# A change to a kernel

A Trainium2 kernel in raw Bass for eight cores. Each change is traced through the code before it is run; then its result is given, and at the end why.

## The inputs

From the reference program:

~~~python
D_MODEL = 1024
BATCH = 8
SEQ = 8192
DEPTH = 1
HG_HEADS = 4
HG_DK = 128
HG_DV = 128
HG_WIDTH = HG_HEADS * HG_DK
HG_VWIDTH = HG_HEADS * HG_DV
HG_CHUNK = 32
ATT_HEADS = 8
ATT_KV_HEADS = 2
ATT_GROUP = ATT_HEADS // ATT_KV_HEADS
ATT_HD = 64
ATT_WIDTH = ATT_HEADS * ATT_HD
ATT_KV_WIDTH = ATT_KV_HEADS * ATT_HD
WINDOW = 128
D_FF = 2816
CONV_W = 3
EPS = 1e-6
HG_Q0 = 0
HG_F0 = HG_Q0 + HG_WIDTH
HG_I0 = HG_F0 + HG_WIDTH
HG_G0 = HG_I0 + HG_VWIDTH
AT_Q0 = HG_G0 + HG_VWIDTH
AT_K0 = AT_Q0 + ATT_WIDTH
AT_V0 = AT_K0 + ATT_KV_WIDTH
GATE_A0 = AT_V0 + ATT_KV_WIDTH
GATE_B0 = GATE_A0 + D_MODEL
IN_COLS = GATE_B0 + D_MODEL
kernel_name = "hgrn2_swa_sink_gated_hybrid"
def setup_inputs(seed: int = 0) -> dict:
    key = jax.random.key(seed)
    ks = jax.random.split(key, 16)
    nrm = lambda k, shape, fan_in: jax.random.normal(k, shape, jnp.float32) * fan_in ** -0.5
    return {
        "x": jax.random.normal(ks[0], (BATCH, SEQ, D_MODEL), jnp.float32),
        "norm1_g": 1.0 + 0.02 * jax.random.normal(ks[1], (DEPTH, D_MODEL), jnp.float32),
        "w_in": nrm(ks[2], (DEPTH, D_MODEL, IN_COLS), D_MODEL),
        "hgrn_lb_logits": 0.1 * jax.random.normal(ks[3], (DEPTH + 1, HG_WIDTH), jnp.float32),
        "hgrn_out_g": 1.0 + 0.02 * jax.random.normal(ks[4], (DEPTH, HG_DV), jnp.float32),
        "q_norm_g": 1.0 + 0.02 * jax.random.normal(ks[5], (DEPTH, ATT_HD), jnp.float32),
        "k_norm_g": 1.0 + 0.02 * jax.random.normal(ks[6], (DEPTH, ATT_HD), jnp.float32),
        "attn_sinks": 0.5 * jax.random.normal(ks[7], (DEPTH, ATT_HEADS), jnp.float32),
        "w_branch_a": nrm(ks[8], (DEPTH, HG_VWIDTH, D_MODEL), HG_VWIDTH),
        "w_branch_b": nrm(ks[9], (DEPTH, ATT_WIDTH, D_MODEL), ATT_WIDTH),
        "w_out": nrm(ks[10], (DEPTH, D_MODEL, D_MODEL), D_MODEL),
        "norm2_g": 1.0 + 0.02 * jax.random.normal(ks[11], (DEPTH, D_MODEL), jnp.float32),
        "w_up": nrm(ks[12], (DEPTH, D_MODEL, 2 * D_FF), D_MODEL),
        "conv_w": nrm(ks[13], (DEPTH, CONV_W, D_FF), CONV_W),
        "conv_b": 0.02 * jax.random.normal(ks[14], (DEPTH, D_FF), jnp.float32),
        "w_down": nrm(ks[15], (DEPTH, D_FF, D_MODEL), D_FF),
    }
~~~

## The kernel

This version passes the check below. Parts that the changes do not touch are left out, as marked.

~~~python
from contextlib import ExitStack
import numpy as np
import ml_dtypes
import concourse.bass as bass
import concourse.mybir as mybir
from concourse.bass_utils import run_bass_kernel_spmd
F32 = mybir.dt.float32
BF16 = mybir.dt.bfloat16
AF = mybir.ActivationFunctionType
ALU = mybir.AluOpType
AX = mybir.AxisListType
N_CORES = 8
D = 1024
SEQ = 8192
T = 512
NB = T // 128
DFF = 2816
NFC = DFF // 128
EPS = 1e-6
MM = 0.2158
LEAD, SLACK, X1_FROM, XR_AT = 20.0, 10.0, 17, 3
DUE = ((0.0, 0.0), (0.2, 0.0), (2.4, 0.667), (3.2, 1.0))
HOLD, PATIENCE = 5.0, 0.8
BIAS_FIRST = -20.0
NORM_AT, MLP_AT, F_AFTER = (3, 4, 5, 6), (16, 18, 20, 21), ("aq", 2, 0)
BIAS = dict(w=-5.0, kt=-3.0, ot=-6.0, hT=-3.0, h2T=-3.0, ws=3.0, ys=3.0, x1s=1.0, sT=-1.0, osq=-1.0, eexp=-0.5, Rb=-0.5, sadd=-0.5, sdec=-0.5)
N_XT, N_W, N_XS, N_FA, N_BA, N_EF = 8, 9, 4, 8, 16, 3
CAP_A, CAP_F, CAP_FIRST = 5, 4, 8
DN_FROM = 34
HG_Q0, HG_F0, HG_I0, HG_G0, AT_Q0, AT_K0, GA0, GB0 = 0, 512, 1024, 1536, 2048, 2560, 2816, 3840
def _host_consts():
    c = {}
    bf = ml_dtypes.bfloat16
    c["ident"] = np.eye(128, dtype=np.float32).astype(bf)
    s = np.arange(128)[:, None]
    t = np.arange(128)[None, :]
    c["mask_st"] = (s <= t).astype(np.float32)
    blk = np.zeros((128, 128), dtype=np.float32)
    blk[:64, :64] = 1.0
    blk[64:, 64:] = 1.0
    c["blk64"] = blk.astype(bf)
    sm = np.ones((128, T), dtype=np.float32)
    sm[:, 0::128] = 0.0
    c["scanmask"] = sm.astype(bf)
    dm = np.zeros((128, 2, 2, 4, 128), dtype=np.float64)
    for kv in range(2):
        for g in range(4):
            hh = kv * 4 + g
            slope = 2.0 ** (-8.0 * (hh + 1) / 8.0)
            d_cur = (t - s).astype(np.float64)
            d_prev = d_cur + 128.0
            dm[:, kv, 1, g, :] = np.where(d_cur >= 0, -slope * d_cur, -30000.0)
            dm[:, kv, 0, g, :] = np.where(d_prev < 128, -slope * d_prev, -30000.0)
    c["dm"] = dm.astype(np.float32).astype(bf)
    return c
def _pieces():
    ps = []
    def add(kind, name, loads, perm=None):
        ps.append(dict(kind=kind, name=name, loads=loads, perm=perm))
    for nm, c0 in (("f", HG_F0), ("q", HG_Q0)):
        for j in range(2):
            add("A", (nm, j), [("w_in", 0, c0 + j * 256, 8, 0, 256)])
    for j in range(2):
        add("A", ("aq", j), [("w_in", 0, AT_Q0 + j * 128, 8, 0, 128), ("w_in", 0, AT_Q0 + 256 + j * 128, 8, 128, 128)], "q")
    add("A", ("akv", 0), [("w_in", 0, AT_K0, 8, 0, 256)])
    for j in range(2):
        add("A", ("i", j), [("w_in", j * 512, HG_I0, 4, 0, 512)])
    for j in range(2):
        add("A", ("g", j), [("w_in", 0, HG_G0 + j * 256, 8, 0, 256)])
    for j in range(8):
        add("A", ("gab", j), [("w_in", 0, GA0 + j * 128, 8, 0, 128), ("w_in", 0, GB0 + j * 128, 8, 128, 128)])
    for j in range(4):
        add("A", ("wab", j), [("w_a", 0, j * 256, 4, 0, 256), ("w_b", 0, j * 256, 4, 0, 256)])
    for hf in range(2):
        for j in range(2):
            add("A", ("wo", hf * 2 + j), [("w_out", j * 512, hf * 512, 4, 0, 512)])
# ... lines 77 to 105 left out
CF = dict(g1=(0, 8), g2=(8, 8), lbl=(16, 8), og=(24, 1), qg=(25, 1), kg=(26, 1), sink=(27, 4), gqrow=(32, 64), gkrow=(96, 64),
          cw=(160, 66), cb=(226, 22))
CFN = 248
CB = dict(ident=(0, 128), blk64=(128, 128), scan=(256, 512))
CBN = 768
class Ring:
    def __init__(self, n):
        self.free = [(i, None) for i in range(n)]
        self.slot = {}
        self.before = {}
        self.asking = []
    def take(self, key):
        i, held = self.free.pop(0)
        self.slot[key] = i
        self.before[key] = held
    def give(self, key):
        self.free.append((self.slot[key], key))
class Plan:
    LONG = dict(nsq=1.04, fsq=1.04, trc=.48, f_tanh=.48, q_tanh=.48, g_tanh=.48, ga_tanh=.48, gb_tanh=.48, lg=.52, exn=.52, exp=.52,
# ... lines 125 to 130 left out
    MOVE = dict(xn=1.65, xm=1.65, xr=1.65, x1=1.65, x1s=1.65, ys=1.65, hT=1.9, h2T=1.9, kt=1.0, ot=1.0, w=1.65, ws=1.65, wc=3.7)
    TABLES = dict(f_tanh=(0, 2), q_tanh=(0, 2), g_tanh=(0, 2), ga_tanh=(0, 2), gb_tanh=(0, 2), gelu=(2,), lg=(1,), aqln=(1,), rdln=(1,),
                  exn=(0, 1), exp=(0, 1), gdec=(0, 1), aqexp=(0, 1), eexp=(0, 1), rdexp=(0, 1))
    def __init__(self, ntile):
# ... lines 135 to 144 left out
        self.xs = Ring(N_XS)
        self.xt = Ring(N_XT)
        self.w = Ring(N_W)
        self.held = {"A": 0, "F": 0}
# ... lines 149 to 152 left out
    def later(self, when, what, *args):
        self.events.append((when, self.tick, what, args))
        self.tick += 1
        i = len(self.events) - 1
        while i and self.events[(i - 1) // 2] > self.events[i]:
            j = (i - 1) // 2
            self.events[i], self.events[j] = self.events[j], self.events[i]
            i = j
# ... lines 161 to 174 left out
    def go(self, chain):
        for ask in chain:
            kind = ask[0]
            if kind == "done":
                if ask[1] in self.fin:
                    continue
                self.await_.setdefault(ask[1], []).append(chain)
            elif kind == "slots":
                ring, keys = ask[1], ask[2:]
                if not ring.asking and len(ring.free) >= len(keys):
                    for k in keys:
                        ring.take(k)
                    continue
                ring.asking.append((keys, chain))
            elif kind == "room":
                self.queueing[ask[1]] = chain
            elif kind == "at":
                self.later(max(self.now, ask[1]), "go", chain)
            else:
                eng, key = ask
                self.queue[eng].append((self.now + (BIAS_FIRST if key[0] == "xn" and key[1] < 2 else BIAS.get(key[0], 0.0)), self.tick, key, chain, self.now))
                self.tick += 1
                self.idle.add(eng)
            return
    def give(self, ring, key):
        if ring is self.fa and ring.slot[key] >= N_FA and ("g", 1, 0) in self.end:
            return
        ring.give(key)
        if ring is self.fa and ("g", 1, 0) in self.end:
            ring.free = [f for f in ring.free if f[0] < N_FA]
        while ring.asking and len(ring.free) >= len(ring.asking[0][0]):
            keys, chain = ring.asking.pop(0)
            for k in keys:
                ring.take(k)
            self.later(self.now, "go", chain)
    def finish(self, key, chain):
        self.fin[key] = self.now
        for c in self.await_.pop(key, ()):
            self.go(c)
        if chain is not None:
            self.go(chain)
    def pick(self, eng):
# ... lines 217 to 221 left out
            def rank(e):
                t = self.TABLES.get(e[2][0])
                return e[0] + (0.0 if t is None or self.table in t else HOLD), e[1]
# ... lines 225 to 241 left out
        if eng == "dma":
            if key[0] != "wc":
                self.order["sp"].append(key)
            self.later(self.now + long + 2.2, "finish", key, chain)
        else:
            self.order[eng].append(key)
            if key[0] == "wc":
                self.later(self.now + long, "go", chain)
            else:
                self.later(self.now + long + 0.16, "finish", key, chain)
        self.later(self.now + long, "poke", eng)
    def cost(self, u):
        k = u[0]
        if k in ("f", "q", "aq", "k", "i", "g", "ga", "gb", "wo", "G", "V"):
            return 8 * MM
        if k == "v":
            return 32 * 0.0558
        if k in ("aqn", "kn", "N"):
            return MM
        if k == "sc":
            return 0.28
        if k in ("S", "U", "tr"):
            return 4 * 0.0558
        if k == "O":
            return 8 * 0.0558
        if k in ("av", "wa", "wb"):
            return 4 * MM
        if k == "dn":
            return min(8, NFC - 8 * u[3]) * 0.1092
        return 2.0
    def block(self, t, b, fill):
        fill = list(fill)
        n = max(1, len(fill) // 4)
        part = [fill[i * n:(i + 1) * n] for i in range(3)] + [fill[3 * n:]]
        out = []
        if t * NB + b > 0:
            out += [("sc", t, b, 0)]
        out += [("sc", t, b, 1)] + part[0] + [("S", t, b), ("U", t, b)] + part[1] + [("O", t, b)] + part[2]
        if b > 0:
            out += [("av", t, b - 1)]
        return out + part[3]
    def a_units(self, t):
        u = []
        if t < 2:
            for b in range(NB):
                u += ([("wu", 0, b)] if t == 0 else []) + [("tr", t, b, 0), ("tr", t, b, 1)]
        u += [("f", t, h) for h in range(4)] + [("q", t, h) for h in range(4)]
        for j in range(4):
            u.append(("aq", t, j))
            if j:
                u.append(("aqn", t, j - 1))
        u += [("k", t), ("aqn", t, 3), ("v", t), ("kn", t)]
        u += [("i", t, b) for b in range(4)] + [("g", t, h) for h in range(4)]
        fill = [(g, t, j) for j in range(8) for g in ("ga", "gb")]
        if t == 1:
            u += fill
            fill = []
        for b in range(NB):
            u += self.block(t, b, fill[3 * b:3 * b + 3])
        u += [("av", t, 3)] + fill[12:]
        for dc in range(8):
            u.append(("wa", t, dc))
            if dc > 1:
                u.append(("wb", t, dc - 2))
        u += [("wb", t, 6), ("wb", t, 7)]
        return u + [("wo", t, b, hf) for hf in range(2) for b in range(NB)]
    def f_units(self, t):
        u = []
        for c in range(NFC):
            u.append(("G", t, c))
            if c:
                u.append(("V", t, c - 1))
        u.append(("V", t, NFC - 1))
        return u + [("dn", t, q, j, b) for q in range(4) for j in range(3) for b in range(NB)]
    def needs(self, u):
        k, t = u[0], u[1]
        if k == "tr":
            return [("nmul", t, u[2])]
        if k in ("f", "q", "aq", "k", "v", "i", "g", "ga", "gb"):
            return [("trc", t, b, hf) for b in range(NB) for hf in range(2)] if t < 2 else [("hT", t, b) for b in range(NB)]
        if k == "aqn":
            return [("aqsq", t, u[2])]
        if k == "kn":
            return [("aqsq", t, 4)]
        if k == "sc":
            return [("aqmul", t, j) for j in range(4)] + ([("aqmul", t, 4)] if u[2] + u[3] else [("kncp", t)])
        if k == "S":
            return [("kd", t, h) for h in range(4)] + [("qs2", t, h) for h in range(4)]
        if k == "U":
            return [("kt", t, u[2]), ("icopy", t, u[2])]
        if k == "O":
            return [("sT", t, u[2]), ("Rb", t, u[2])]
        if k == "av":
            return [("eexp", t, u[2], kb, kv) for kb in ((1,) if t * NB + u[2] == 0 else (0, 1)) for kv in range(2)] + [("vcopy", t, 1)] + ([("vtcp", t)] if t and u[2] == 0 else [])
        if k == "wa":
            return [("gmix", t, b) for b in range(NB)]
        if k == "wb":
            return [("avmul", t, b, 1) for b in range(NB)]
        if k == "wo":
            return [("mxs", t, dc) for dc in range(8)]
        if k in ("G", "V"):
            return [("h2T", t, b) for b in range(NB)]
        if k == "dn":
            return [("fv", t, c) for c in range(8 * u[3], min(NFC, 8 * u[3] + 8))]
        return []
    def fills(self, u):
        return u[0] != "dn" or (u[3] == 0 and u[4] % 2 == 0)
    def ready(self, u):
        return (not self.fills(u) or len(self.bank.free) >= len(self.banks_of(u))) and all(k in self.fin for k in self.load_of.get(u, ())) \
            and all(n in self.fin for n in self.needs(u))
    def due(self, x):
        for (a0, f0), (a1, f1) in zip(DUE, DUE[1:]):
            if x < a1:
                return f0 + (x - a0) / (a1 - a0) * (f1 - f0)
        return DUE[-1][1] + x - DUE[-1][0]
    def choose(self):
# ... lines 358 to 366 left out
        if len(self.streams) == 2:
            late = self.spent[0] - LEAD - self.spent[1]
        else:
            late = self.due(self.spent[0] / self.full[0]) * self.full[1] - self.spent[1]
        rank = []
        for i, s in enumerate((one, two)):
            if s and self.ready(s[0]):
                ahead = late if i == 0 else -late
                if ahead < SLACK or not (two if i == 0 else one):
                    rank.append((ahead, i))
        if not rank:
            return None
# ... lines 379 to 382 left out
    def run_pe(self):
        while self.free["pe"] <= self.now + 1e-9 and self.streams:
# ... lines 385 to 387 left out
            if self.now > self.free["pe"] + 0.05:
                self.lost.append((round(self.free["pe"], 2), round(self.now - self.free["pe"], 2), u))
            if self.fills(u):
                for bk in self.banks_of(u):
                    self.bank.take(bk)
            self.order["pe"].append(u)
            self.start[u] = self.now
            self.free["pe"] = self.end[u] = self.now + self.cost(u)
            self.later(self.end[u] + 0.17, "unit", u)
            self.later(self.end[u], "poke", "pe")
    def run(self):
# ... lines 399 to 401 left out
        self.queue = {e: [] for e in ("act", "dve", "pool", "dma")}
# ... lines 403 to 409 left out
        if n > 1:
            for i in range(4):
                self.xt.take(("own", i))
        for t in range(min(2, n)):
            for b in range(NB):
# ... lines 415 to 418 left out
        while self.events:
# ... lines 420 to 428 left out
            self.run_pe()
        assert not self.streams, (self.now, [s[0] for s in self.streams[0] if s], [(n, r.asking[0][0]) for n, r in (("fa", self.fa), ("ba", self.ba), ("xt", self.xt), ("xs", self.xs), ("ef", self.ef)) if r.asking], [(u, [k for k in self.needs(u) if k not in self.fin]) for u in [s[0] for s in self.streams[0] if s]])
    def unit(self, u):
        self.finish(u, None)
        for key in self.load_of.get(u, ()):
            self.uses[key] -= 1
            if self.uses[key] == 0:
                self.last_use[key] = u
                self.go(self.drop(key))
        self.go(self.after(u))
    def weights(self):
# ... lines 440 to 443 left out
        self.uses = {}
        self.first = {"A": [], "F": []}
        def use(t, name, u):
            if (name, t) not in self.uses:
                self.first["F" if name[0] in ("up", "dn") else "A"].append((name, t))
                self.uses[name, t] = 0
            self.load_of.setdefault(u, []).append((name, t))
            self.uses[name, t] += 1
        for t in range(self.ntile):
            k = 0 if t < 2 else t
            for u in self.a_units(t):
# ... lines 455 to 462 left out
                elif nm in ("ga", "gb"):
                    use(k, ("gab", u[2]), u)
                elif nm in ("wa", "wb"):
                    use(k, ("wab", u[2] // 2), u)
                elif nm == "wo":
# ... lines 468 to 471 left out
    def keep(self, name):
        return 1 if name[0] == "dn" and self.pidx[name] - 27 >= DN_FROM else 0
    def fetch(self, kind):
        if kind == "F":
            yield "done", F_AFTER
        for key in self.first[kind]:
            while self.held[kind] >= (CAP_F if kind == "F" else CAP_FIRST if key[1] < 3 else CAP_A):
                yield "room", kind
            self.held[kind] += 1
            yield "slots", self.w, key
            self.go(self.bring(*key))
            if key[1] <= self.keep(key[0]):
                yield "done", ("issued",) + key
    def bring(self, name, t):
        if t <= self.keep(name):
            yield "done", ("xn", 0, 1)
            yield "pool", ("wc", name, t)
            self.finish(("issued", name, t), None)
            yield "dma", ("wc", name, t)
            self.finish((name, t), None)
            if t == self.keep(name):
                yield "dma", ("ws", name, t)
        else:
            yield "dma", ("w", name, t)
            self.finish((name, t), None)
    def drop(self, key):
        if key[1] == self.keep(key[0]):
            yield "done", ("ws",) + key
        self.give(self.w, key)
        kind = "F" if key[0][0] in ("up", "dn") else "A"
        self.held[kind] -= 1
        if kind in self.queueing:
            self.go(self.queueing.pop(kind))
    def norm_rows(self, t, b):
        yield "slots", self.xt, ("xn", t, b)
        yield "slots", self.xs, ("xa", t, b)
        yield "dma", ("xn", t, b)
# ... lines 509 to 513 left out
        yield "dve", ("nmul", t, b)
        self.give(self.xt, ("xn", t, b))
        if t >= 2:
            yield "done", ("gb", 0 if t == 2 else t - 1, 7)
            yield "dma", ("hT", t, b)
            self.give(self.xs, ("xa", t, b))
    def mlp_rows(self, t, b):
        yield "done", ("x1s", t, b)
        yield "slots", self.xt, ("xm", t, b)
        yield "slots", self.xs, ("xf", t, b)
        yield "dma", ("xm", t, b)
# ... lines 525 to 527 left out
        yield "dve", ("fmul", t, b)
        self.give(self.xt, ("xm", t, b))
        if t > 0:
            yield "done", ("V", t - 1, NFC - 1)
# ... lines 532 to 535 left out
    def rows(self, kind, t, b):
        yield "slots", self.xt, (kind, t, b)
        yield "dma", (kind, t, b)
    def decay(self, t, h):
# ... lines 540 to 552 left out
        yield "dve", ("gsm", t, h)
        yield "act", ("exn", t, h)
        self.go(self.queries(t, h))
        yield "act", ("exp", t, h)
        if t > 1:
            yield "done", ("U", 0 if t == 2 else t - 1, 3)
        yield "dve", ("kd", t, h)
        self.give(self.fa, ("lg", t, h))
        self.give(self.fa, ("kf", t, h))
        if all(("kd", t, i) in self.fin for i in range(4)):
            yield "act", ("gdec", t)
            for b in range(NB):
                self.go(self.turn(t, b))
            if t > 0:
                yield "done", ("sadd", t - 1, 3)
            self.go(self.state(t, 0))
    def queries(self, t, h):
        yield "done", ("q_mul", t, h)
        yield "dve", ("qs2", t, h)
        self.give(self.fa, ("cm", t, h))
    def turn(self, t, b):
        yield "slots", self.ba, ("kt", t, b)
        yield "dma", ("kt", t, b)
    def state(self, t, b):
        yield "dve", ("sdec", t, b)
        yield "slots", self.ba, ("Rb", t, b)
        yield "act", ("Rb", t, b)
    def scores(self, t, b, kb, kv):
        key = (t, b, kb, kv)
        yield "slots", self.fa, ("ef",) + key
        yield "dve", ("efadd",) + key
        self.give(self.bank, ("sc", t, b, kb, kv))
        yield "slots", self.ba, ("ep",) + key
        yield "act", ("eexp",) + key
        self.give(self.fa, ("ef",) + key)
    def copy_on(self, kind, t):
        if t < self.ntile:
            if t == 2:
                yield "done", ("sc", 0, 1, 0) if kind == "kncp" else ("av", 0, 0)
            elif t > 2:
                yield "done", ("sc", t - 2, 0, 0) if kind == "kncp" else ("av", t - 2, 0)
            yield "pool", (kind, t)
    def after(self, u):
        k, t = u[0], u[1]
        fa, ba, bank = self.fa, self.ba, self.bank
        first_mlp = (0, 0) if self.ntile == 1 else (1, 0)
        if k == "tr":
            b, hf = u[2:]
            if hf == 1:
                self.give(self.xs, ("xa", t, b))
            yield "act", ("trc", t, b, hf)
            self.give(bank, u)
        elif k == "f":
            h = u[2]
            yield "slots", fa, ("kf", t, h)
            yield "act", ("f_tanh", t, h)
            self.give(bank, u)
            self.go(self.decay(t, h))
            yield "dve", ("f_aff", t, h)
        elif k == "q":
            h = u[2]
            if t > 1:
                yield "done", ("O", 0 if t == 2 else t - 1, 3)
            yield "slots", fa, ("th", t, h)
            yield "act", ("q_tanh", t, h)
            yield "dve", ("q_mul", t, h)
            self.give(bank, u)
            self.give(fa, ("th", t, h))
        elif k in ("aq", "k"):
            j = u[2] if k == "aq" else 4
            yield "slots", ba, ("aqsq", t, j)
            yield "act", ("aqsq", t, j)
        elif k in ("aqn", "kn"):
            j = u[2] if k == "aqn" else 4
            self.give(ba, ("aqsq", t, j))
            yield "slots", fa, ("aqln", t, j)
            yield "act", ("aqln", t, j)
            self.give(bank, u)
            yield "act", ("aqexp", t, j)
            yield "dve", ("aqmul", t, j)
            self.give(bank, ("aq", t, j) if j < 4 else ("k", t))
            self.give(fa, ("aqln", t, j))
            if j == 4:
                self.go(self.copy_on("kncp", t + 1))
        elif k == "v":
            yield "act", ("vcopy", t, 0)
            yield "act", ("vcopy", t, 1)
            self.give(bank, u)
            self.go(self.copy_on("vtcp", t + 1))
        elif k == "i":
            yield "act", ("icopy", t, u[2])
# ... lines 644 to 651 left out
        elif k in ("ga", "gb"):
            yield "act", (k + "_tanh", t, u[2])
            self.give(bank, u)
            if k == "ga" and t != 1 and u[2] in NORM_AT:
                s = 2 if t == 0 else t + 1
                if s < self.ntile:
                    self.go(self.norm_rows(s, NORM_AT.index(u[2])))
        elif k == "sc":
            b, kb = u[2:]
            for kv in range(2):
                self.go(self.scores(t, b, kb, kv))
        elif k == "av":
            b = u[2]
            for kb in ((1,) if t * NB + b == 0 else (0, 1)):
# ... lines 666 to 672 left out
            for kv in range(2):
                yield "dve", ("avmul", t, b, kv)
                self.give(bank, u + (kv,))
            self.give(fa, ("rd", t, b))
        elif k == "S":
            b = u[2]
            yield "slots", ba, ("sT", t, b)
            yield "dve", ("sT", t, b)
            self.give(bank, u)
        elif k == "U":
            b = u[2]
            self.give(ba, ("kt", t, b))
            yield "done", ("Rb", t, b)
            yield "dve", ("sadd", t, b)
            self.give(bank, u)
            if b + 1 < NB:
                self.go(self.state(t, b + 1))
        elif k == "O":
            b = u[2]
            self.give(ba, ("sT", t, b))
            self.give(ba, ("Rb", t, b))
            yield "slots", fa, ("nl", t, b)
            yield "act", ("osq", t, b)
            yield "dve", ("ored", t, b)
            self.give(fa, ("nl", t, b))
            yield "dve", ("oeps", t, b)
            yield "pool", ("opow", t, b)
            yield "slots", ba, ("on", t, b), ("ot", t, b)
            yield "dve", ("omul", t, b)
            self.give(bank, u)
            yield "dma", ("ot", t, b)
            self.give(ba, ("on", t, b))
            for h in range(4):
                yield "done", ("g_mul", t, h)
            yield "dve", ("gmix", t, b)
            self.give(ba, ("ot", t, b))
        elif k == "wa":
            yield "done", ("ga_tanh", t, u[2])
            yield "dve", ("mxa", t, u[2])
            self.give(bank, u)
        elif k == "wb":
            dc = u[2]
            yield "done", ("gb_tanh", t, dc)
            yield "dve", ("mxb", t, dc)
            self.give(bank, u)
            if t == 1 and dc == 7:
                for i in range(4):
                    self.give(self.xt, ("own", i))
            if dc == XR_AT:
                for b in range(NB):
                    self.go(self.rows("xr", t, b))
            yield "done", ("mxa", t, dc)
            yield "pool", ("mxs", t, dc)
        elif k == "wo":
            b, hf = u[2:]
            yield "done", ("xr", t, b)
            yield "dve", ("res", t, b, hf)
            self.give(bank, u)
            if hf == 1:
                yield "dma", ("x1s", t, b)
                self.give(self.xt, ("xr", t, b))
                if t == 0:
                    self.go(self.mlp_rows(0, b))
        elif k == "G":
            c = u[2]
            yield "slots", self.ef, (t, c)
            self.go(self.halo_in(t, c))
            yield "act", ("fid", t, c)
            yield "done", ("hin", t, c)
            yield "dve", ("fs1", t, c)
            self.go(self.halo_out(t, c))
            yield "dve", ("fs2", t, c)
            self.give(bank, u)
            yield "act", ("gelu", t, c)
        elif k == "V":
            c = u[2]
            yield "done", ("gelu", t, c)
            yield "dve", ("fv", t, c)
            self.give(bank, u)
            if X1_FROM <= c < X1_FROM + NB:
                self.go(self.rows("x1", t, c - X1_FROM))
            if c in MLP_AT and t + 1 < self.ntile:
                self.go(self.mlp_rows(t + 1, MLP_AT.index(c)))
            yield "done", ("hout", t, c)
            self.give(self.ef, (t, c))
        elif k == "dn" and u[3] == 2 and u[4] % 2:
            q = u[2]
            for b in (u[4] - 1, u[4]):
                yield "done", ("x1", t, b)
                yield "dve", ("yadd", t, q, b)
                if q == 3:
                    self.go(self.out(t, b))
            self.give(bank, self.banks_of(u)[0])
    def out(self, t, b):
        yield "dma", ("ys", t, b)
        self.give(self.xt, ("x1", t, b))
    def halo_in(self, t, c):
        if t > 0:
            yield "done", ("hout", t - 1, c)
        yield "pool", ("hin", t, c)
    def halo_out(self, t, c):
        yield "pool", ("hout", t, c)
    def count(self):
# ... lines 776 to 781 left out
        for k in self.order["pe"]:
            for bk in self.banks_of(k):
                s = "bank%d" % self.bank.slot[bk]
                n[s] = n.get(s, 0) + 1
                self.counts[bk] = self.counts[k] = (s, n[s])
        slots = {"xn": (self.xt, "xt"), "xr": (self.xt, "xt"), "x1s": (self.xt, "xt"), "xm": (self.xt, "xt"), "x1": (self.xt, "xt"), "ys": (self.xt, "xt")}
        same = {"x1s": "xr", "ys": "x1"}
        for e in ("sp", "pool"):
# ... lines 790 to 804 left out
    def banks_of(self, u):
        if u[0] == "wu":
            return []
        if u[0] in ("sc", "av"):
            return [u + (kv,) for kv in range(2)]
        if u[0] == "dn":
            return [u[:3] + (u[4] // 2,)]
        return [u]
READ_BY = {"f": "f_tanh", "q": "q_mul", "i": "icopy", "g": "g_mul", "S": "sT", "U": "sadd", "O": "omul",
           "ga": "ga_tanh", "gb": "gb_tanh", "wa": "mxa", "wb": "mxb", "wo": "res", "G": "fs2", "V": "fv", "dn": "yadd", "sc": "efadd",
           "av": "avmul", "tr": "trc"}
class Engine:
    def __init__(self, h, sems):
        self.h = h
        self.sems = sems
        self.met = {}
    def wait_ge(self, sem, value):
        if self.met.get(sem, 0) < value:
            self.met[sem] = value
            self.h.wait_ge(self.sems[sem], value)
def build_program(seq=SEQ):
    ntile = seq // T
    nc = bass.Bass("TRN2", target_bir_lowering=False, dynamic_dma_scratch_size=4096)
    dt_in = lambda name, shape, dt=F32: nc.dram_tensor(name, list(shape), dt, kind="ExternalInput").ap()
# ... lines 829 to 837 left out
    y_d = nc.dram_tensor("y", [seq, D], F32, kind="ExternalOutput").ap()
    wscr = nc.dram_tensor("wscr", [npiece, 128, 2048], BF16, kind="Internal").ap()
    x1_d = nc.dram_tensor("x1scr", [seq, D], F32, kind="Internal").ap()
    with ExitStack() as es:
        def sb(name, shape, dt):
            return es.enter_context(nc.sbuf_tensor(name, list(shape), dt))
        def several(name, n, shape, dt):
            return [sb(f"{name}{i}", [128] + list(shape), dt) for i in range(n)]
# ... lines 846 to 850 left out
        def cfv(n_):
            return cft[:, CF[n_][0]:CF[n_][0] + CF[n_][1]]
        def cbv(n_):
            return cbt[:, CB[n_][0]:CB[n_][0] + CB[n_][1]]
# ... lines 855 to 879 left out
        wt = several("w", N_W, [2048], BF16)
        xt = several("xt", N_XT, [D], F32)
        xs = several("xs", N_XS, [D], BF16)
        fa = several("fa", N_FA, [T], F32)
        ba = several("ba", N_BA, [T], BF16)
        ef = several("ef", N_EF, [2, T + 1], F32)
        banks = [es.enter_context(nc.psum_tensor(f"psum{i}", [128, 512], F32)) for i in range(8)]
        x1v = [xt[plan.xt.slot["own", i] if ntile > 1 else 7][:].bitcast(BF16).rearrange("p (a n) -> p a n", a=4) for i in range(4)]
        class Set:
            pass
        own = []
        for i in range(2):
            o = Set()
# ... lines 893 to 896 left out
            else:
                o.hT, o.qs, o.gs, o.kd = h2T, act[:, 16:20, :], x1v[0], x1v[1]
                o.vtm, o.qn, o.mixT, o.gbuf = x1v[2], x1v[3], act[:, 0:8, :], act[:, 8:16, :]
            own.append(o)
        def of(t):
            return own[1 if t == 1 else 0]
        def prior(t):
            return None if t < 2 else 0 if t == 2 else t - 1
        def done(*key):
            return plan.counts[key]
        def bank(*key):
            return banks[plan.bank.slot[key]]
        def FA(*key):
            i = plan.fa.slot[key]
            return fa[i] if i < N_FA else ef[(i - N_FA) // 2][:, (i - N_FA) % 2, 0:T]
        def BA(*key):
            return ba[plan.ba.slot[key]]
        def wtile(*key):
            return wt[plan.w.slot[key]]
        def cut(b):
            return slice(b * 128, (b + 1) * 128)
# ... lines 918 to 920 left out
        sems = {n_: es.enter_context(nc.semaphore("s_" + n_)) for n_ in names}
        block = es.enter_context(nc.Block())
        def loaded(e, u):
            for key in plan.load_of[u]:
                name, t = key
                e.wait_ge(*done("w" if ("w",) + key in plan.counts else "wc", name, t))
# ... lines 927 to 949 left out
                e.wait_ge(*done("g_mul", *a))
            elif k in ("kf", "lg"):
                e.wait_ge(*done("kd", *a))
            elif k == "cm":
                e.wait_ge(*done("qs2", *a))
            elif k == "aqln":
                e.wait_ge(*done("aqmul", *a))
            elif k == "ef":
                e.wait_ge(*done("eexp", *a))
            elif k == "rd":
                e.wait_ge(*done("avmul", *a, 1))
            else:
                e.wait_ge(*done("ored", *a))
        def ba_read(e, *key):
            was = plan.ba.before[key]
            if was is None:
                return
            k, a = was[0], was[1:]
            if k == "aqsq":
                e.wait_ge(*(done("aqn", *a) if a[1] < 4 else done("kn", a[0])))
            elif k == "kt":
                e.wait_ge(*done("U", *a))
            elif k == "ep":
                e.wait_ge(*done("av", a[0], a[1], a[3]))
            elif k == "on":
                e.wait_ge(*done("ot", *a))
            elif k == "ot":
                e.wait_ge(*done("gmix", *a))
            else:
                e.wait_ge(*done("O", *a))
        def xs_read(e, *key):
            was = plan.xs.before[key]
            if was is None:
                return
            k, t, b = was
            if k == "xa" and t < 2:
                e.wait_ge(*done("tr", t, b, 1))
            else:
                e.wait_ge(*done("hT" if k == "xa" else "h2T", t, b))
        def xt_read(e, *key):
            was = plan.xt.before[key]
            if was is None:
                return
            k, a = was[0], was[1:]
            if k == "own":
                e.wait_ge(*done("wb", 1, 7))
            elif k == "xr":
                e.wait_ge(*done("x1s", *a))
            elif k == "x1":
                e.wait_ge(*done("ys", *a))
            else:
                e.wait_ge(*done("nmul" if k == "xn" else "fmul", *a))
        def slot_used(e, *key):
            was = plan.w.before[key]
            if was is None:
                return
            u = plan.last_use[was]
            e.wait_ge(*done(*u))
            if ("ws",) + was in plan.counts:
                e.wait_ge(*done("ws", *was))
        def sp_program(h):
            e = Engine(h, sems)
            def inc(inst, *key):
                inst.then_inc(sems[done(*key)[0]], 16)
            first = True
            for key in plan.order["sp"]:
                k, a = key[0], key[1:]
                if k == "xn":
                    t, b = a
                    xt_read(e, *key)
                    r0 = t * T + b * 128
                    inc(h.dma_start(out=xt[plan.xt.slot[key]][:], in_=x_d[r0:r0 + 128, :]), *key)
                    if (t, b) == (0, 1):
                        h.dma_start(out=mask_st[:], in_=c_mask).then_inc(sems["mask"], 16)
                    if (t, b) == (0, 3):
                        h.dma_start(out=dm[:], in_=c_dm.rearrange("p a b g t -> p a b (g t)")).then_inc(sems["dm"], 16)
                        h.dma_start(out=gB[1][:], in_=c_g[1]).then_inc(sems["gB1"], 16)
                elif k == "hT":
                    t, b = a
                    e.wait_ge(*done("nmul", t, b))
                    e.wait_ge(*done("gb", prior(t), 7))
                    inc(h.dma_start(out=of(t).hT[:, :, cut(b)], in_=xs[plan.xs.slot["xa", t, b]][:], transpose=True), *key)
                elif k == "kt":
                    t, b = a
                    ba_read(e, *key)
                    e.wait_ge(*done("kd", t, 3))
                    inc(h.dma_start(out=h4(BA(*key)[:]), in_=of(t).kd[:, b, :], transpose=True), *key)
                elif k == "ot":
                    t, b = a
                    ba_read(e, *key)
                    e.wait_ge(*done("omul", *a))
# ... lines 1041 to 1052 left out
                elif k == "xr":
                    t, b = a
                    xt_read(e, *key)
                    r0 = t * T + b * 128
                    inc(h.dma_start(out=xt[plan.xt.slot[key]][:], in_=x_d[r0:r0 + 128, :]), *key)
                elif k == "x1s":
                    t, b = a
                    r0 = t * T + b * 128
                    e.wait_ge(*done("res", t, b, 1))
                    inc(h.dma_start(out=x1_d[r0:r0 + 128, :], in_=xt[plan.xt.slot["xr", t, b]][:]), *key)
                elif k == "xm":
                    t, b = a
                    xt_read(e, *key)
                    r0 = t * T + b * 128
                    e.wait_ge(*done("x1s", t, b))
                    inc(h.dma_start(out=xt[plan.xt.slot[key]][:], in_=x1_d[r0:r0 + 128, :]), *key)
                elif k == "h2T":
                    t, b = a
# ... lines 1071 to 1076 left out
                elif k == "x1":
# ... lines 1078 to 1080 left out
                    e.wait_ge(*done("x1s", t, b))
                    inc(h.dma_start(out=xt[plan.xt.slot[key]][:], in_=x1_d[r0:r0 + 128, :]), *key)
                elif k == "ys":
                    t, b = a
                    r0 = t * T + b * 128
                    e.wait_ge(*done("yadd", t, 3, b))
                    inc(h.dma_start(out=y_d[r0:r0 + 128, :], in_=xt[plan.xt.slot["x1", t, b]][:]), *key)
            for b in range(NB):
                e.wait_ge(*done("ys", ntile - 1, b))
            for i in range(N_XT):
                e.wait_ge("xt%d" % i, max(v for s, v in plan.counts.values() if s == "xt%d" % i))
        def act_program(h):
            e = Engine(h, sems)
# ... lines 1094 to 1101 left out
            def go(inst, *key):
                inst.then_inc(sems[key[0]], 1)
            for key in plan.order["act"]:
# ... lines 1105 to 1107 left out
                if k in ("nsq", "fsq"):
# ... lines 1109 to 1113 left out
                    if t > 0:
                        e.wait_ge(*done("nmul" if w == 0 else "fmul", t - 1, b))
                    go(h.activation(out=xs[plan.xs.slot[u]][:], in_=xt[plan.xt.slot[x]][:], func=AF.Square, scale=1.0 / 32.0, accum_out=nst[w][:, b, 0:1]), *key)
                elif k == "trc":
                    _, b, hf = a
# ... lines 1119 to 1163 left out
                elif k == "vcopy":
# ... lines 1165 to 1171 left out
                    if t > 1:
                        e.wait_ge(*done("av", t - 2, 3, 1))
                    go(h.activation(out=vtz2[t % 2][kv][:, 1:NB + 1, vs], in_=h4(bank("v", t)[:])[:, :, vs], func=AF.Copy), *key)
                elif k == "icopy":
# ... lines 1176 to 1228 left out
        def dve_program(h):
# ... lines 1230 to 1247 left out
            def go(inst, *key):
                inst.then_inc(sems[key[0]], 1)
            for key in plan.order["dve"]:
# ... lines 1251 to 1259 left out
                elif k in ("nmul", "fmul"):
# ... lines 1261 to 1264 left out
                    u = ("xa" if w == 0 else "xf",) + a
                    go(h.scalar_tensor_tensor(out=xs[plan.xs.slot[u]][:], in0=xt[plan.xt.slot[x]][:], scalar=nst[w][:, b, 2:3], in1=gB[w][:], op0=ALU.mult, op1=ALU.mult), *key)
                elif k == "ddcp":
                    e.wait_ge("zero", 8)
# ... lines 1269 to 1282 left out
                elif k == "g_mul":
                    if prior(t) is not None:
                        e.wait_ge(*done("wa", prior(t), 7))
                    e.wait_ge(*done("g_tanh", *a))
                    go(h.scalar_tensor_tensor(out=o.gs[:, a[1], :], in0=FA("gt", *a)[:], scalar=1.0, in1=bank("g", *a)[:], op0=ALU.add, op1=ALU.mult), *key)
# ... lines 1288 to 1320 left out
                elif k == "aqmul":
                    j = a[1]
                    e.wait_ge(*done("aqexp", *a))
                    if j < 4:
                        e.wait_ge("qg", 1)
                        if prior(t) is not None:
                            e.wait_ge(*done("wb", prior(t), 7))
                        go(h.scalar_tensor_tensor(out=o.qn[:, j, :], in0=bank("aq", t, j)[:], scalar=qg[:, 0:1], in1=FA("aqln", *a)[:], op0=ALU.mult, op1=ALU.mult), *key)
                    else:
# ... lines 1330 to 1339 left out
                elif k == "rdadd":
# ... lines 1341 to 1343 left out
                    e.wait_ge("sink", 1)
                    e.wait_ge(*done("av", *a))
                    sink = sinkexp[hs[1 - kv], :].rearrange("p (g o) -> p g o", o=1).broadcast_to([64, 4, 128])
                    go(h.tensor_tensor(out=h4(FA("rd", t, b)[hs[kv], :]), in0=h4(bank("av", *a)[hs[1 - kv], :]), in1=sink, op=ALU.add), *key)
                elif k == "avmul":
                    _, b, kv = a
                    e.wait_ge(*done("rdexp", t, b))
                    go(h.tensor_tensor(out=o.qn[hs[kv], :, cut(b)], in0=h4(bank("av", *a)[hs[kv], :]), in1=h4(FA("rd", t, b)[hs[kv], :]), op=ALU.mult), *key)
                elif k == "sT":
                    ba_read(e, "sT", *a)
# ... lines 1354 to 1369 left out
                    go(h.tensor_tensor(out=S32[:], in0=S32[:], in1=h4(bank("U", *a)[:]), op=ALU.add), *key)
# ... lines 1371 to 1386 left out
                    go(h.tensor_tensor(out=h4(BA("on", *a)[:]), in0=h4(bank("O", *a)[:]), in1=rstd, op=ALU.mult), *key)
# ... lines 1388 to 1394 left out
                elif k == "mxa":
                    e.wait_ge(*done("ga_tanh", *a))
                    e.wait_ge(*done("wa", *a))
                    m = o.mixT[:, a[1], :]
                    go(h.scalar_tensor_tensor(out=m, in0=m, scalar=1.0, in1=bank("wa", *a)[:], op0=ALU.add, op1=ALU.mult), *key)
                elif k == "mxb":
                    e.wait_ge(*done("gb_tanh", *a))
                    e.wait_ge(*done("wb", *a))
                    m = o.gbuf[:, a[1], :]
                    go(h.scalar_tensor_tensor(out=m, in0=m, scalar=1.0, in1=bank("wb", *a)[:], op0=ALU.add, op1=ALU.mult), *key)
                elif k == "res":
                    _, b, hf = a
                    e.wait_ge(*done("xr", t, b))
                    e.wait_ge(*done("wo", *a))
                    x = xt[plan.xt.slot["xr", t, b]][:, hf * 512:(hf + 1) * 512]
                    go(h.scalar_tensor_tensor(out=x, in0=bank("wo", *a)[:], scalar=0.5, in1=x, op0=ALU.mult, op1=ALU.add), *key)
                elif k == "fs1":
# ... lines 1412 to 1430 left out
                elif k == "yadd":
                    _, q, b = a
                    e.wait_ge(*done("x1", t, b))
                    e.wait_ge(*done("dn", t, q, b // 2))
                    x = xt[plan.xt.slot["x1", t, b]][:, q * 256:(q + 1) * 256]
                    go(h.tensor_tensor(out=x, in0=bank("dn", t, q, b // 2)[:, (b % 2) * 256:(b % 2 + 1) * 256], in1=x, op=ALU.add), *key)
        def pool_program(h):
            e = Engine(h, sems)
            h.memset(epsc[:], EPS).then_inc(sems["eps"], 1)
            h.memset(mhalf[:], -0.5).then_inc(sems["mh"], 1)
            first = True
            def go(inst, *key):
                inst.then_inc(sems[key[0]], 1)
            for key in plan.order["pool"]:
                k, a = key[0], key[1:]
                if first and k != "wc":
                    first = False
                    h.memset(S32[:], 0.0).then_inc(sems["zero"], 1)
                    for i_ in range(2):
# ... lines 1450 to 1476 left out
                elif k == "vtcp":
                    t = a[0]
                    e.wait_ge(*done("vcopy", t - 1, 1))
                    if t > 1:
                        e.wait_ge(*done("av", t - 2, 0, 1))
                    for kv in range(2):
                        vs = slice(kv * 64, (kv + 1) * 64)
# ... lines 1484 to 1492 left out
                elif k == "mxs":
                    t, dc = a
                    e.wait_ge(*done("mxa", *a))
                    e.wait_ge(*done("mxb", *a))
                    m = of(t).mixT[:, dc, :]
                    go(h.tensor_tensor(out=m, in0=m, in1=of(t).gbuf[:, dc, :], op=ALU.add), *key)
                elif k == "hin":
                    t, c = a
# ... lines 1501 to 1517 left out
        def pe_program(h):
            e = Engine(h, sems)
            def fill(inst, *bk):
                inst.then_inc(sems[done(*bk)[0]], 1)
            def h_ready(t):
                for b in range(NB):
                    if t < 2:
                        e.wait_ge(*done("trc", t, b, 0))
                        e.wait_ge(*done("trc", t, b, 1))
                    else:
                        e.wait_ge(*done("hT", t, b))
            def product(u, w, c0, src, stride=256):
                for kc in range(8):
                    inst = h.matmul(bank(*u)[:], lhsT=w[:, kc * stride + c0:kc * stride + c0 + 128], rhs=src[:, kc, :], start=kc == 0, stop=kc == 7)
                fill(inst, *u)
            for u in plan.order["pe"]:
                k, t = u[0], u[1]
# ... lines 1535 to 1546 left out
                if k == "tr":
# ... lines 1548 to 1551 left out
                    for c4 in range(4):
                        inst = h.matmul(bank(*u)[:, cut(c4)], lhsT=x[:, cut(hf * 4 + c4)], rhs=ident, start=True, stop=True)
                    fill(inst, *u)
                elif k in ("f", "q", "aq", "g"):
                    h_ready(t)
# ... lines 1557 to 1638 left out
                elif k == "wo":
                    _, b, hf = a
                    ws = [wtile(*key) for key in plan.load_of[u]]
                    for dc in range(8):
                        e.wait_ge(*done("mxs", t, dc))
                        inst = h.matmul(bank(*u)[:], lhsT=o.mixT[:, dc, cut(b)], rhs=ws[dc // 4][:, (dc % 4) * 512:(dc % 4 + 1) * 512], start=dc == 0, stop=dc == 7)
                    fill(inst, *u)
# ... lines 1646 to 1659 left out
        def _(h):
            sp_program(h)
        @block.scalar
        def _(h):
            act_program(h)
        @block.vector
        def _(h):
            dve_program(h)
        @block.gpsimd
        def _(h):
            pool_program(h)
        @block.tensor
        def _(h):
            pe_program(h)
    build_program.plan = plan
    return nc
def _in_maps(inputs, seq, n_cores):
# ... lines 1677 to 1682 left out
    def put(n_, a):
        cf[:, CF[n_][0]:CF[n_][0] + CF[n_][1]] = a
# ... lines 1685 to 1688 left out
    put("qg", np.tile(f("q_norm_g")[0], 2).reshape(128, 1))
    put("kg", np.tile(f("k_norm_g")[0], 2).reshape(128, 1))
# ... lines 1691 to 1699 left out
    shared["c_g"] = np.stack([np.tile(f("norm1_g")[0], (128, 1)), np.tile(f("norm2_g")[0], (128, 1))])
# ... lines 1701 to 1706 left out
def kernel(**inputs):
    nc = build_program(SEQ)
    maps = _in_maps(inputs, SEQ, N_CORES)
    res_ = run_bass_kernel_spmd(nc, maps, core_ids=list(range(N_CORES)))
    out = np.stack([np.asarray(r["y"], dtype=np.float32) for r in res_.results], axis=0)
    return out
~~~

## The check

Each version is built for the chip and then run in the instruction-level simulator with its race detector on. The run must end, and the outputs must be finite and agree with the reference within bounds. A version can fail by a data race, a semaphore race, a deadlock, NaN or inf, wrong values, a read of memory that it has not written, or a refusal by the build. The simulator fills memory that was never written with NaN and refuses most reads of bytes that still belong to an earlier tile. The race detector takes semaphore waits and drains, with what follows from them, as order. Queue order serves between TensorE's matmuls and transposes, except in the row-tile case below; on another engine it does not order a compute instruction's write after an earlier compute instruction's read, whatever the distance. It also counts as data races, when nothing orders them, two engines on one PSUM bank and 32-partition quadrant, reads included; two matmuls from different row tiles of one tiling mode into one bank and quadrant; and two Pool instructions in which different Q7 cores both read or both write the same 16 partitions, the cores being counted from each operand's start partition. A wait on an engine's compute instruction covers its earlier compute instructions. Most reads of SBUF or PSUM bytes last written under another tensor's name are refused, padding included.

## Change 1, to the kernel above

~~~diff
--- before.py
+++ after.py
@@ -294,16 +294,17 @@
         u += [("i", t, b) for b in range(4)] + [("g", t, h) for h in range(4)]
         fill = [(g, t, j) for j in range(8) for g in ("ga", "gb")]
         if t == 1:
-            u += fill
-            fill = []
+            u += fill[:8]
+            fill = fill[8:]
         for b in range(NB):
-            u += self.block(t, b, fill[3 * b:3 * b + 3])
-        u += [("av", t, 3)] + fill[12:]
+            u += self.block(t, b, fill[b:b + 1] if t == 1 else fill[3 * b:3 * b + 3])
+        u += [("av", t, 3)] + fill[4 if t == 1 else 12:]
+        first, then = ("wb", "wa") if t < 2 else ("wa", "wb")
         for dc in range(8):
-            u.append(("wa", t, dc))
+            u.append((first, t, dc))
             if dc > 1:
-                u.append(("wb", t, dc - 2))
-        u += [("wb", t, 6), ("wb", t, 7)]
+                u.append((then, t, dc - 2))
+        u += [(then, t, 6), (then, t, 7)]
         return u + [("wo", t, b, hf) for hf in range(2) for b in range(NB)]
     def f_units(self, t):
         u = []
~~~

### Trace

1. Hunks in order.
- For t == 1, `u += fill[:8]` puts only ga/gb 0..3 before the blocks. One fill goes in each block and `fill[4:]` (ga/gb 6 and 7) follows `av(1,3)`. This touches PE order, gab weight pieces, mixT and gbuf of tile 1.
- `first, then = ("wb", "wa") if t < 2` swaps the two branch products for tiles 0 and 1. This touches PE order, wab pieces, banks, the DVE order of mxa/mxb, and whatever hangs on "wb 7 is last".

2. Fill split. For t = 1 the original list has 16 entries: 8 up front, then `fill[b:b+1]` takes entries 0..3 of the remaining 8, then `fill[4:]` takes 4. 8 + 4 + 4 = 16, with none lost or doubled. In `block`, n = max(1, 1//4) = 1, so part[0] holds the one unit and the others are empty. `gb(1,7)` now sits directly before `wb(1,0)`; earlier it stood before block 0.

3. Can weights deadlock? `k = 0 if t < 2 else t` makes tiles 0 and 1 share one load of each A piece. With `N_W` = 9 and `CAP_FIRST` = 8, the two tiles must therefore run side by side, tile 1 behind by about `LEAD` = 20. Tile 1's blocks need tile 0's state (`yield "done", ("sadd", t - 1, 3)`). U(0,3) comes after fills 0..9 of tile 0, which are gab0 to gab4. Tile 1 consumes gab0..3 before its blocks, so up to gab4..7 and wab0..3 (8 pieces) can be held while tile 0 goes through U(0,3). Both tiles use the pieces in the same order. No cycle appears in the printed lines.

4. The order of the swap, by hand: wb0, wb1, wb2, wa0, wb3, wa1, wb4, wa2, wb5, wa3, wb6, wa4, wb7, wa5, then `u += [(then, t, 6), (then, t, 7)]` gives wa6, wa7. Three wa units follow wb7.

5. Do mxs and the wab pieces survive the swap? The wb chain does `yield "done", ("mxa", t, dc)` before mxs, and Pool waits for both mxa and mxb, so either order works. `self.last_use[key] = u` is recorded as the plan runs, so `slot_used` waits on the wa unit when that is last. `g_mul` waits on `done("wa", prior(t), 7)` and `aqmul` on `done("wb", prior(t), 7)`, each naming its own reader. Those close.

6. What else treats wb7 as the end? Tile 1's buffers are overlays: `o.gs, o.kd = ... x1v[0], x1v[1]`, `o.vtm, o.qn = x1v[2], x1v[3]`, and x1v[i] is the xt tile of `("own", i)`. They are released by `if t == 1 and dc == 7: ... self.give(self.xt, ("own", i))` in the wb branch. The next owner's wait is `if k == "own": e.wait_ge(*done("wb", 1, 7))`.
Who reads gs? The matmul lines of wa are left out, but wa needs `("gmix", t, b)`, and the g_mul line guards its write of `o.gs` by wa(prior, 7); so wa reads gs. Before the change wa7 preceded wb7 on PE, so waiting for wb7 covered it. Now wa(1,5), wa(1,6) and wa(1,7) read x1v[0] after wb(1,7). The wait no longer covers them.

7. Is the slot of own 0 retaken while nothing else orders it? SP issues these DMAs, so an earlier SP wait could cover. One that would is x1s(1,b): it waits res(1,b,1), which follows wo, all mxs, mxa(1,7) and so wa(1,7). The question is whether a taker precedes x1s(1,0) in SP order.
The xt ring has 8 slots: four own and four others. xr(0,0..3) take the four others after mxb(0,3) and keep each until x1s(0,b).
x1s(0,b) needs wo(0,b,1), which uses pieces wo2 and wo3. In fetch order the last A pieces are wab0..3, wo0..3, eight in all. With `CAP_FIRST` = 8, wo3 can be requested only after gab7 is dropped, and its shared use ends at gb(1,7). Step 2 moved gb(1,7) directly before wb(1,0).

8. Times from there, with gb(1,7) at 0. Piece wo3 takes `wc=3.7` plus 2.2, so about 6. The wb/wa units cost 4 × 0.2158 = 0.86 each, so wb(1,3) is fifth and ends near 4.3; mxb(1,3) soon after asks for xr(1,0..3) by `XR_AT`. At that moment xr(0) still fills the four ordinary slots, as x1s(0,0) cannot have run. So xr(1) queues in `asking`.
wo(0,0,1) costs 1.73, then res, then x1s with 1.65 + 2.2, so the first slot returns near 13 or later. wb(1,7) is the thirteenth unit, near 11 alone and later when interleaved. At its mxb the four own slots are given.

9. Who gets them? The waiting demand is xr(1,0..3), and behind it xm(0,0..3), which `mlp_rows(0, b)` asks for after x1s(0,b). That is eight requests for four returning slots plus four own slots. If xr(0)'s slots are not yet back, xr(1,b) takes own 0 at once; if xr(1) has them all, the first xm(0,b) takes own 0. xm(0,b) waits only `x1s(0,b)` and wb(1,7); xr(1,b) waits only wb(1,7). Both come before x1s(1,0), which still needs wo(1,0,0) to wo(1,0,1), more than 8 further.

10. Does another wait cover wa(1,7)? Earlier SP waits of this stretch name tile 0's res, tile 1's omul and the like; none printed follows wa(1,7). The sp_program lines for ot and h2T are partly left out, but h2T(0) would belong with gb(1,7), earlier than wa. The chooser's hidden lines could shift the times, not the missing wait.

11. An early consequence could be a wrong value in tile 1's gated branch, but the detector goes by order, and with no wait covering the read, a DMA write against a PE read of the same SBUF bytes is unordered whatever the timing.

12. Weighing: the fill split alone closes. The swap breaks the release of the "own" tiles, and the split makes its use at that time nearly sure by holding back wo3. The forecast is a data race between an xr or xm load into xt slot own 0 and the wa(1,5..7) matmuls that read gs there.

Verdict before the run: it fails with a data race (chance of passing: 9 in 100).

### Result

The version failed with a data race.

~~~text
RaceCondition: Single-core race (core 0)
WRITE(xt0) without proper synchronization with prior op READ(xt0) which is PE instruction #1125, but this WRITE is only synchronized with PE instructions through #1112. The current op is SDMA packets on HWDGE queue of SP (qSPDynamicHW) engines 0,1,2,3,4,5,6,7,8,9,10,11,12,13,14,15 (#73 on engine 0).
Prior Instruction I-22857 :  PE Matmult out=[dt.float32@psum5_set:[[512, 128], [1, 512]]] in=[dt.bfloat16@xt0_set:[[2048, 128], [1, 512]], dt.bfloat16@w4_set+128:[[2048, 128], [1, 128]]] start_tensor_calc=True stop_tensor_calc=False tile_size=(128, 128) tile_position=(0, 0) 
Current Instruction I-189 :  SP DMACopy out=[dt.float32@xt0_set:[[1024, 128], [1, 1024]]] in=[dt.float32@x_set+655360:[[1024, 128], [1, 1024]]] queue=qSPDynamicHW mode=Copy oob_is_err=True cce_op=AluOpType.bypass single_packet=False ant_dge_precooked=True  update:S[s_xt0]+=16
~~~

## Trying a fix

Step 6 found it. I-189 reads x at element 655360, row 640: xr(1,1) into xt0. #1125, reading head 0 of gs, is likely a later odd wa of tile 1. Both the release and the wait must name wa(1,7), now last.

~~~diff
--- before.py
+++ after.py
@@ -712,4 +712,7 @@
             yield "dve", ("mxa", t, u[2])
             self.give(bank, u)
+            if t == 1 and u[2] == 7:
+                for i in range(4):
+                    self.give(self.xt, ("own", i))
         elif k == "wb":
             dc = u[2]
@@ -717,7 +720,4 @@
             yield "dve", ("mxb", t, dc)
             self.give(bank, u)
-            if t == 1 and dc == 7:
-                for i in range(4):
-                    self.give(self.xt, ("own", i))
             if dc == XR_AT:
                 for b in range(NB):
@@ -994,5 +994,5 @@
             k, a = was[0], was[1:]
             if k == "own":
-                e.wait_ge(*done("wb", 1, 7))
+                e.wait_ge(*done("wa", 1, 7))
             elif k == "xr":
                 e.wait_ge(*done("x1s", *a))
~~~

wa(1,7) follows wb(1,7) on PE, so one wait covers the readers of all four overlays. Moving the release with it keeps the planned SP order free of a load that waits for work planned later. The xr and xm requests merely queue longer, and no wa unit needs those slots. The remaining risk is a left-out wait that the moved gb(1,7) or the swapped products upset and that this race hid. Chance of passing: 80 in 100.

The patched version passed the check.

The pass confirms that naming `wa(1,7)` in both the release and the wait removes the reported race and that no second fault showed; it was not run on a chip. This cures the fault and keeps both halves of the change. It orders a little more than is needed: own 1 to 3 are also held past `wb(1,7)`, though `qn` needs no more than that. A release and wait per own tile would be the finer place. Neither hunk was tested alone.

## Why change 1 failed

A write must be ordered after an earlier read of the same bytes; the check's race detector applies this to a DMA against a PE read. Before the change `wa(1,7)` preceded `wb(1,7)` on PE, so the wait on the latter covered every reader of the own tiles. On a chip, x rows could overwrite `gs` while the matmuls read it; the Trainium skill's architecture overview calls unsynchronised concurrent access to one memory a real hazard.

The trace in hindsight. The forecast was right. Step 6 decided it, with "The wait no longer covers them." The deciding steps 4, 6 and 9 hold, and the counts in steps 3, 7 and 8 agree with the code. The result settles steps 9 and 10: a load into own 0 did come with no other covering wait. That wa reads `gs` was inferred in step 6, its matmul lines being left out; the message bears it out. Step 8's times and step 10's remark on h2T rested partly on left-out lines. Step 12's claim that the split makes the use "nearly sure" was not tested. The patched version keeps the split and the swap and passes, which agrees with step 12 that the fill split closes.

To carry over. When a reordering moves the last reader of an overlaid buffer, look up each release and each wait that names the old last unit, and check that it still follows every reader of those bytes.
